# A change to a kernel

A Trainium2 kernel in raw Bass. Each change is traced through the code before it is run; then its result is given, and at the end why.

## The inputs

From the reference program:

~~~python
D_MODEL = 1024
BATCH = 1
SEQ = 1024
DEPTH = 1
HEAD_DIM = 64
N_Q_HEADS = 8
N_KV_HEADS = 2
Q_PER_KV = N_Q_HEADS // N_KV_HEADS
ATTN_WIDTH = N_Q_HEADS * HEAD_DIM
KV_WIDTH = N_KV_HEADS * HEAD_DIM
WINDOW = 128
ATTN_BLOCK = 128
N_BUCKETS = 32
MAX_DISTANCE = 128
GMLP_GROUPS = 8
GMLP_GROUP_DIM = 64
GMLP_WIDTH = GMLP_GROUPS * GMLP_GROUP_DIM
GMLP_CHUNK = 128
N_BRANCH = 2
IN_WIDTH = ATTN_WIDTH + 2 * KV_WIDTH + 2 * GMLP_WIDTH + N_BRANCH * D_MODEL
PEER_HEADS = 8
PEER_NKEYS = 128
PEER_N_EXPERTS = PEER_NKEYS * PEER_NKEYS
PEER_KEY_DIM = 256
PEER_HALF = PEER_KEY_DIM // 2
PEER_TOPK = 16
PEER_TOKEN_BLOCK = 128
EPS = 1e-6
NEG_INF = -1e30
kernel_name = "hybrid_swa_gmlp_peer_block"
_drawn_inputs = setup_inputs
def setup_inputs(seed: int = 0) -> dict:
    key = jax.random.key(seed)
    ks = jax.random.split(key, 20)
    f32 = jnp.float32
    L, D = DEPTH, D_MODEL
    nrm = lambda k, shape, scale: jax.random.normal(k, shape, f32) * scale
    return {
        "x": nrm(ks[0], (BATCH, SEQ, D), 1.0),
        "mix_norm_w": 1.0 + nrm(ks[1], (L, D), 0.02),
        "w_in": nrm(ks[2], (L, D, IN_WIDTH), D ** -0.5),
        "rel_bias": nrm(ks[3], (N_BUCKETS, N_Q_HEADS), 0.3),
        "attn_sinks": nrm(ks[4], (L, N_Q_HEADS), 0.5),
        "w_branch_attn": nrm(ks[5], (L, ATTN_WIDTH, D), ATTN_WIDTH ** -0.5),
        "gmlp_ln_w": 1.0 + nrm(ks[6], (L, GMLP_WIDTH), 0.02),
        "gmlp_ln_b": nrm(ks[7], (L, GMLP_WIDTH), 0.02),
        "gmlp_w_s": nrm(ks[8], (L, GMLP_GROUPS, GMLP_CHUNK, GMLP_CHUNK), GMLP_CHUNK ** -0.5),
        "gmlp_b_s": 1.0 + nrm(ks[9], (L, GMLP_GROUPS, GMLP_CHUNK), 0.1),
        "w_branch_gmlp": nrm(ks[10], (L, GMLP_WIDTH, D), GMLP_WIDTH ** -0.5),
        "w_out": nrm(ks[11], (L, D, D), D ** -0.5),
        "ffn_norm_w": 1.0 + nrm(ks[12], (L, D), 0.02),
        "peer_w_q": nrm(ks[13], (L, D, PEER_HEADS * PEER_KEY_DIM), D ** -0.5),
        "peer_keys_1": nrm(ks[14], (L, PEER_NKEYS, PEER_HALF), PEER_HALF ** -0.5),
        "peer_keys_2": nrm(ks[15], (L, PEER_NKEYS, PEER_HALF), PEER_HALF ** -0.5),
        "peer_u": nrm(ks[16], (L, PEER_N_EXPERTS, D), D ** -0.5),
        "peer_v": nrm(ks[17], (L, PEER_N_EXPERTS, D), PEER_HEADS ** -0.5),
        "final_norm_w": 1.0 + nrm(ks[18], (D,), 0.02),
    }
def setup_inputs(seed=0):
    import zlib
    import numpy as np
    out = dict(_drawn_inputs(seed))
    spreads = {}
    factors = {'attn_sinks': 8.0,
     'gmlp_ln_w': 13.036,
     'gmlp_ln_b': 12.83,
     'final_norm_w': 8.393,
     'rel_bias': 2.966,
     'ffn_norm_w': 3.121}
    for name, (base, spread) in spreads.items():
        noise = np.random.default_rng([zlib.crc32(name.encode()), seed]).standard_normal(out[name].shape)
        drawn = base * np.exp(spread * noise) if base else spread * noise
        out[name] = __import__('jax').numpy.asarray(drawn.astype(out[name].dtype))
    for name, factor in factors.items():
        out[name] = (out[name] * factor).astype(out[name].dtype)
    return out
~~~

## The kernel

This version passes the check below. Parts that the changes do not touch are left out, as marked.

~~~python
from contextlib import ExitStack
import numpy as np
import concourse.bass as bass
from concourse import mybir
ALU = mybir.AluOpType
ACT = mybir.ActivationFunctionType
AX = mybir.AxisListType
F32 = mybir.dt.float32
F32R = mybir.dt.float32r
U32 = mybir.dt.uint32
P = 128
D = 1024
SEQ = 1024
TILES = SEQ // P
KO = D // P
HEADS = 8
# ... lines 17 to 19 left out
WB = WIDTH // P
BUCKETS = 32
MAX_DISTANCE = 128
EPS = 1e-6
NEG_INF = -1e30
GROUP = 512
GROUPS = SEQ // GROUP
GT = GROUP // P
BANKS = 4
SLOTS = 8
CHUNK = D
STAGES = 4
# ... lines 32 to 39 stand in the diff
N_GV = N_GU + WB
N_GATE = N_GV + GT
# ... lines 42 to 47 stand in the diff
TOPK = 16
RING = 8
# ... lines 50 to 69 stand in the diff
E_FINW = E_FFNW + D
E_IOTA = E_FINW + D
EXP_COLS = E_IOTA + TOPK
class Chain:
    def __init__(self, eng, sem):
        self.eng, self.sem, self.n = eng, sem, 0
    def mark(self, ins):
        self.n += 1
        return ins.then_inc(self.sem, 1)
    def wait(self):
        self.eng.wait_ge(self.sem, self.n)
    def step(self, ins):
        self.mark(ins)
        self.wait()
# ... lines 84 to 90 stand in the diff
        def sem(name):
            return ctx.enter_context(nc.semaphore(name))
        x = sb("x", [P, GT, D])
        hT_high = sb("hT_high", [P, KO, GROUP], F32R)
        hT_low = sb("hT_low", [P, KO, GROUP], F32R)
        qT = sb("qT", [P, WB, GROUP])
        kT = sb("kT", [P, P + GROUP])
        vtok = sb("vtok", [P, GT + 1, P])
        guv = sb("guv", [P, 2 * WB * GROUP])
        guT = guv[:, 0:WB * GROUP].rearrange("p (b t) -> p b t", b=WB)
        gv = guv[:, WB * GROUP:].rearrange("p (t m) -> p t m", t=GT)
        merged = guv[:].rearrange("p (t k m) -> p t k m", t=GT, k=KO)
        gates = sb("gates", [P, 2 * KO, GROUP])
# ... lines 104 to 107 left out
        stage = sb("stage", [P, STAGES, CHUNK])
        w_high = sb("w_high", [P, SPLITS, CHUNK], F32R)
        w_low = sb("w_low", [P, SPLITS, CHUNK], F32R)
        par = sb("par", [P, MIX_COLS])
        bias_own = sb("bias_own", [P, HEADS, P])
        bias_prev = sb("bias_prev", [P, HEADS, P])
        before_first = sb("before_first", [P, 1])
        probs = sb("probs", [P, HEADS * P + HEADS])
        pt_own = sb("pt_own", [P, HEADS, P])
        pt_prev = probs[:, 0:HEADS * P].rearrange("p (h i) -> p h i", h=HEADS)
# ... lines 118 to 126 left out
        ln_rstd = sb("ln_rstd", [P, GT])
        eps = sb("eps", [P, 1])
        bank = ctx.enter_context(nc.psum_tensor("bank", [P, BANKS, GROUP], F32))
        logits = ctx.enter_context(nc.psum_tensor("logits", [P, HEADS, 2 * P], F32))
        lflat = logits[:].rearrange("p h j -> p (h j)")
        ptT = lflat[:, 0:HEADS * P].rearrange("p (h i) -> p h i", h=HEADS)
# ... lines 133 to 139 stand in the diff
        high_ready = sem("high_ready")
        split_ready = sem("split_ready")
        split_free = sem("split_free")
        hT_ready = sem("hT_ready")
        consts_set = sem("consts_set")
        rms_ready = sem("rms_ready")
        hn_ready = sem("hn_ready")
        product_done = sem("product_done")
        act_taken = sem("act_taken")
        dve_taken = sem("dve_taken")
        rel_done = sem("rel_done")
        bias_ready = sem("bias_ready")
        carry_ready = sem("carry_ready")
# ... lines 153 to 156 left out
        shifted_ready = sem("shifted_ready")
        exp_done = sem("exp_done")
        probs_ready = sem("probs_ready")
        pt_done = sem("pt_done")
        pt_masked = sem("pt_masked")
        pv_done = sem("pv_done")
# ... lines 163 to 174 stand in the diff
            nth = s // STAGES
            if s % STAGES < QKV_CHUNKS - STAGES:
                return g * (2 * ROUNDS) + (r * 2 + nth)
# ... lines 178 to 247 stand in the diff
                    return [w[:, n % SPLITS, :].rearrange(shape, **dims) for w in (w_high, w_low)]
                used = []
                def release(ins):
                    if used:
                        used.pop()
                        ins.then_inc(split_free, 1)
                def three(out, stationary, moving, start, stop):
                    first = pe.matmul(out, stationary[0], moving[0], start=start, stop=False)
                    pe.matmul(out, stationary[0], moving[1], start=False, stop=False)
                    return first, pe.matmul(out, stationary[1], moving[0], start=False, stop=stop)
                def rows_of_weights(n, r, s):
                    w = chunk_in(r, s, "p (k m) -> p k m", k=KO)
                    bank_free(n)
                    for k in range(KO):
                        first, last = three(bank[:, n % BANKS, :], [a[:, k, :] for a in w],
                                            [hT_high[:, k, :], hT_low[:, k, :]], k == 0, k == KO - 1)
                        if k == 0:
# ... lines 265 to 280 stand in the diff
                def tokens(k, t):
                    return [a[:, k, t * P:(t + 1) * P] for a in (hT_high, hT_low)]
                w = chunk_in(0, WB + 1, "p (k m) -> p k m", k=KO)
                bank_free(N_V)
                for t in range(GT):
                    for k in range(KO):
                        first, last = three(bank[:, N_V % BANKS, t * P:(t + 1) * P], tokens(k, t), [a[:, k, :] for a in w],
# ... lines 288 to 290 left out
                last.then_inc(product_done, 1)
# ... lines 292 to 294 left out
                for c in range(4):
                    w = chunk_in(1, WB + c, "p (k m) -> p k m", k=2)
                    for t in range(GT):
                        if c == 0:
                            bank_free(N_GV + t)
                        for k in range(2):
                            first, last = three(bank[:, (N_GV + t) % BANKS, :], tokens(2 * c + k, t), [a[:, k, :] for a in w],
                                                c == 0 and k == 0, c == 3 and k == 1)
                            if t == 0 and k == 0:
                                release(first)
                        if c == 3:
# ... lines 306 to 311 stand in the diff
                        pe.wait_ge(branch_in, g * 2 * GT + 2 * t)
                    for h in range(HEADS):
                        kv, b = h // WB, h % WB
                        rows = slice(kv * HD, (kv + 1) * HD)
                        last = pe.matmul(logits[:, h, :], qT[rows, b, t * P:(t + 1) * P], kT[rows, t * P:(t + 2) * P],
                                         start=True, stop=True)
# ... lines 318 to 325 stand in the diff
                        if h == 0:
                            release(last)
                    last.then_inc(pt_done, 1)
                    pe.wait_ge(vln_ready, g * GT + t + 1)
                    for q in range(HEADS):
# ... lines 331 to 343 stand in the diff
                    for br, src in enumerate(((attnT_high, attnT_low), (gmlpT_high, gmlpT_low))):
                        n = N_BRANCH + 2 * m + br
                        bank_free(n)
                        for k in range(WB):
                            first, last = three(bank[:, n % BANKS, :], [a[:, br, k, :] for a in w], [a[:, k, :] for a in src],
                                                k == 0, k == WB - 1)
                            if br == 0 and k == 0:
# ... lines 351 to 358 stand in the diff
            act.wait_ge(consts_set, 1)
            squares = lflat[:, HEADS * P:]
            def norm(g, t):
                act.wait_ge(x_loaded[t], 16 * g + 16)
# ... lines 363 to 371 stand in the diff
                    return bank[:, n % BANKS, :]
                def high(n):
                    if n >= CHUNKS:
                        return
                    r, s = divmod(n if n < QKV_CHUNKS else n + SLOTS - QKV_CHUNKS, SLOTS)
                    act.wait_ge(stage_loaded[s % STAGES], stage_loads(g, r, s) * 16 + 16)
                    act.wait_ge(split_free, g * CHUNKS + (n + 1))
# ... lines 379 to 389 stand in the diff
                act.wait_ge(carry_ready, g + 1)
                act.activation(kT[:, P:], product(N_K), ACT.Copy).then_inc(act_taken, 1)
                high(WB + 2)
# ... lines 393 to 399 stand in the diff
                for c in range(WB, SLOTS - 1):
                    high(QKV_CHUNKS + c + 2)
                for t in range(GT):
                    act.activation(gv[:, t, :], product(N_GV + t), ACT.Gelu_apprx_tanh).then_inc(act_taken, 1)
                high(QKV_CHUNKS + SLOTS + 1)
                act.wait_ge(ln_var, g + 1)
# ... lines 406 to 412 stand in the diff
                        act.activation(gates[:, n, :], product(N_GATE + n), ACT.Sigmoid).then_inc(act_taken, 1)
# ... lines 414 to 445 stand in the diff
            sinks = par[:, C_SINK:C_SINK + HEADS]
            pm = probs[:, 0:HEADS * P].rearrange("p (h j) -> p h j", h=HEADS)
            psink = probs[:, HEADS * P:]
            def over_keys(a):
                return a.unsqueeze(2).to_broadcast([P, HEADS, P])
            def norm(g, t):
                dve.wait_ge(rms_ready, g * GT + t + 1)
# ... lines 453 to 468 stand in the diff
                chain.wait()
                for t in range(GT):
                    last = dve.bn_aggr(mv[:, t, :], stats[:, t, :])
                last.then_inc(ln_var, 1)
                dve.wait_ge(ln_std_ready, g + 1)
                step(dve.reciprocal(ln_rstd[:], ln_std[:]))
                for t in range(GT):
# ... lines 476 to 478 left out
                    dve.tensor_tensor(gv[:, t, :], gv[:, t, :], lnb, ALU.add).then_inc(vln_ready, 1)
                for t in range(GT):
# ... lines 481 to 491 left out
                    dve.tensor_tensor(pm, pm, over_keys(top[:]), ALU.subtract).then_inc(shifted_ready, 1)
# ... lines 493 to 496 left out
                    dve.tensor_tensor(pm, pm, over_keys(rden[:]), ALU.mult).then_inc(probs_ready, 1)
                    dve.wait_ge(pt_done, g * GT + t + 1)
                    chain.mark(dve.tensor_tensor(pt_own[:], ptT, own01, ALU.mult))
                    dve.tensor_tensor(pt_prev, ptT, prev01, ALU.mult).then_inc(pt_masked, 1)
                    cols = slice(t * P, (t + 1) * P)
                    dve.wait_ge(sg_done, g * GT + t + 1)
                    gated = gv[:, t, :].rearrange("p (b i) -> p b i", b=WB)
                    step(dve.tensor_tensor(gated, sg, bs, ALU.add))
                    step(dve.tensor_tensor(gated, gated, guT[:, :, cols], ALU.mult))
                    step(dve.tensor_copy(gmlpT_high[:, :, cols], gated))
                    dve.tensor_tensor(gmlpT_low[:, :, cols], gated, gmlpT_high[:, :, cols].bitcast(F32),
                                      ALU.subtract).then_inc(branch_in, 1)
                    dve.wait_ge(pv_done, g * GT + t + 1)
# ... lines 510 to 518 stand in the diff
                        n = N_BRANCH + 2 * m + br
# ... lines 520 to 532 stand in the diff
            return ctx.enter_context(nc.sbuf_tensor(name, shape, dt))
        def sem(name):
            return ctx.enter_context(nc.semaphore(name))
        wout = sb("wout", [P, KO, D])
        mt = sb("mt", [P, KO, P])
        wq = sb("wq", [P, PH, KO, 2 * NKEYS])
        rows = sb("rows", [P, RING, 2 * D])
        par = sb("epar", [P, EXP_COLS])
# ... lines 541 to 563 left out
        gate = sb("gate", [P, 2, TOPK])
# ... lines 565 to 575 left out
        turned = ctx.enter_context(nc.psum_tensor("turned", [P, KO, P], F32))
        mixed = ctx.enter_context(nc.psum_tensor("mixed", [P, 2, GROUP], F32))
        query = ctx.enter_context(nc.psum_tensor("query", [P, 4 * P], F32))
        match = ctx.enter_context(nc.psum_tensor("match", [P, 4, NKEYS], F32))
        ident = par[:, E_IDENT:E_IDENT + P]
        params_in = sem("expert_params_in")
# ... lines 582 to 593 left out
        turned_done = sem("turned_done")
# ... lines 595 to 621 left out
        def _(sp):
            sp.dma_start(mt[:].rearrange("p k m -> p (k m)"), merged_in[0]).then_inc(mt_loaded, 16)
            for c in range(2):
                cols = slice(c * GROUP, (c + 1) * GROUP)
                sp.dma_start(wout[:, :, cols], w_out[:, :, cols]).then_inc(wout_in[c], 16)
            sp.dma_start(xt[:], x_in[0]).then_inc(xt_loaded, 16)
            sp.dma_start(par[:], exp_params).then_inc(params_in, 16)
            sp.dma_start(wq[:, 0:2], w_query[:, 0:2]).then_inc(wq_first_in, 16)
            sp.dma_start(wq[:, 2:PH], w_query[:, 2:PH]).then_inc(wq_in, 16)
            sp.sem_inc(x3_free, 1)
            with sp.Fori(0, TILES) as t:
                following = (t + 1) & (TILES - 1)
                sp.wait_ge(xt_free, t + 1)
                sp.sem_inc(xt_claimed, 1)
                sp.dma_start(xt[:], x_in[bass.ds(following, 1)].rearrange("t p d -> (t p) d")).then_inc(xt_loaded, 16)
                sp.dma_start(mt[:].rearrange("p k m -> p (k m)"), merged_in[bass.ds(following, 1)].rearrange(
                    "t p d -> (t p) d")).then_inc(mt_loaded, 16)
                sp.wait_ge(x3_ready, t + 1)
                sp.dma_start(out[bass.ds(t, 1)].rearrange("t p d -> (t p) d"), x3[:]).then_inc(out_stored, 16)
                sp.wait_ge(out_stored, 16 * t + 16)
                sp.sem_inc(x3_free, 1)
            sp.wait_ge(out_stored, 16 * TILES)
        @block.gpsimd
        def _(pool):
            with pool.Fori(0, TILES * PH // 2) as pair:
                for j in range(2):
                    i = pair * 2 + j
                    pool.wait_ge(index_ready, i + 1)
                    for k in range(TOPK):
                        s = k % RING
                        pool.wait_ge(row_free, i * TOPK + (k + 1))
                        pool.sem_inc(slot_claimed, 1)
# ... lines 654 to 658 left out
        def _(pe):
            pe.sem_inc(row_free, RING)
            def mix(t):
                pe.wait_ge(mt_loaded, 16 * t + 16)
                for c in range(2):
                    if isinstance(t, int):
                        pe.wait_ge(wout_in[c], 16)
                    for k in range(KO):
                        last = pe.matmul(mixed[:, c, :], mt[:, k, :], wout[:, k, c * GROUP:(c + 1) * GROUP],
                                         start=(k == 0), stop=(k == KO - 1))
                last.then_inc(mixed_done, 1)
            def turn(t):
                pe.wait_ge(hnext_ready, t + 1)
                for k in range(KO):
                    last = pe.transpose(turned[:, k, :], hnext[:, k * P:(k + 1) * P], ident)
                last.then_inc(turned_done, 1)
            def score(i, h):
                for k in range(KO):
                    w = wq[:, bass.ds(h, 1), k, :].rearrange("p h m -> p (h m)")
                    last = pe.matmul(query[:, 0:2 * P], h2T[:, k, :], w, start=(k == 0), stop=(k == KO - 1))
                last.then_inc(query_done, 1)
                pe.wait_ge(query_out, i + 1)
                for half in range(2):
                    last = pe.transpose(query[:, (2 + half) * P:(3 + half) * P], qtok[:, half * P:(half + 1) * P], ident)
                last.then_inc(qturn_done, 1)
                pe.wait_ge(qhT_ready, i + 1)
                for half in range(2):
                    keys = par[:, E_KEYS + half * NKEYS:E_KEYS + (half + 1) * NKEYS]
                    last = pe.matmul(match[:, half, :], qhT[:, half, :], keys, start=True, stop=True)
                last.then_inc(match_done, 1)
            def add_rows(i, slots):
                for k in slots:
                    s = k % RING
                    pe.wait_ge(diag_ready, i * TOPK + (k + 1))
                    for c in range(2):
                        last = pe.matmul(y[:, c, :], diag[:, s, :], rows[:, s, D + c * GROUP:D + (c + 1) * GROUP],
# ... lines 695 to 725 left out
        def _(act):
            chain = Chain(act, act_chain)
# ... lines 728 to 747 left out
            def gelus(i, j, batches):
                for b in batches:
                    cols = slice(b * BATCH, (b + 1) * BATCH)
# ... lines 751 to 763 left out
            with act.Fori(0, TILES) as t:
# ... lines 765 to 781 left out
                act.activation(rms3[:], ss3[:], ACT.Sqrt, bias=eps[:, 0:1], scale=1.0 / D).then_inc(rms3_ready, 1)
        @block.vector
        def _(dve):
            chain = Chain(dve, dve_chain)
            mark, step = chain.mark, chain.step
            dve.memset(eps[:], EPS).then_inc(consts_set, 1)
            dve.sem_inc(y_free, 1)
            dve.sem_inc(scores_free, 1)
            dve.wait_ge(params_in, 16)
            iota = par[:, E_IOTA:E_IOTA + TOPK]
            def residual(t):
                dve.wait_ge(xt_loaded, 16 * t + 16)
                dve.wait_ge(mixed_done, t + 1)
                dve.tensor_tensor(xt[:], xt[:], mixed[:].rearrange("p c m -> p (c m)"), ALU.add).then_inc(x2_ready, 1)
            def norm_in(t):
# ... lines 797 to 800 left out
                dve.sem_inc(hnext_ready, 1)
            def top(values, spare_values, found, places, sets):
                for c in range(sets):
                    mark(dve.max(found[c][:, 0:8], values[c]))
                chain.wait()
# ... lines 806 to 808 left out
                chain.wait()
                for c in range(sets):
                    mark(dve.max(found[c][:, 8:16], spare_values[c]))
                chain.wait()
                for c in range(sets):
                    mark(dve.max_index(places[c][:, 8:16], found[c][:, 8:16], spare_values[c]))
                chain.wait()
            def best_of_sets(i):
                dve.wait_ge(scores_ready, i + 1)
                dve.sem_inc(scores_seen, 1)
                top([scores[:, c, :] for c in range(2)], [rest[:, c, :] for c in range(2)],
                    [val[:, c, :] for c in range(2)], [ind[:, c, :] for c in range(2)], 2)
                dve.sem_inc(scores_free, 1)
            def best_of_sums():
# ... lines 823 to 827 left out
                dve.sem_inc(best_ready, 1)
            def indices(j):
# ... lines 830 to 837 left out
                dve.scalar_tensor_tensor(out=index[:, j, :], in0=picked[:, 0, :], scalar=float(NKEYS), in1=picked[:, 1, :],
                                         op0=ALU.mult, op1=ALU.add).then_inc(index_ready, 1)
# ... lines 840 to 843 left out
            def diagonals(i, j, b):
                dve.wait_ge(gelu_ready, i * BATCHES + (b + 1))
                for k in range(b * BATCH, (b + 1) * BATCH):
                    dve.tensor_scalar(diag[:, k % RING, :], ident, gelu[:, j, k:k + 1], gate[:, j, k:k + 1],
                                      ALU.mult, ALU.mult).then_inc(diag_ready, 1)
            def head(i, j, following=None):
                for b in range(BATCHES):
                    for k in range(b * BATCH, (b + 1) * BATCH):
                        dve.wait_ge(row_landed[k % RING], 16 * (TOPK // RING) * i + 16 * (k // RING + 1))
                        u = rows[:, k % RING, 0:D]
                        last = dve.tensor_tensor_reduce(out=u, in0=u, in1=hcur[:], scale=1.0,
                                                        scalar=0.0, op0=ALU.mult, op1=ALU.add, accum_out=dots[:, j, k:k + 1])
                    last.then_inc(dots_ready, 1)
# ... lines 857 to 878 left out
            with dve.Fori(0, TILES) as t:
# ... lines 880 to 889 left out
                dve.scalar_tensor_tensor(out=x3[:], in0=x3[:], scalar=rstd3[:, 0:1], in1=par[:, E_FINW:E_FINW + D],
                                         op0=ALU.mult, op1=ALU.mult).then_inc(x3_ready, 1)
                chain.restart()
def distance_buckets():
    n = np.arange(P)
    exact = BUCKETS // 2
    large = exact + (np.log(np.maximum(n, 1) / exact) / np.log(MAX_DISTANCE / exact) * (BUCKETS - exact)).astype(np.int32)
    return np.where(n < exact, n, np.minimum(large, BUCKETS - 1))
def mixer_params(a):
    par = np.zeros((P, MIX_COLS), np.float32)
    i = np.arange(P)
    par[:, C_MIXW:C_SINK] = a["mix_norm_w"][0]
    par[:, C_SINK:C_LNW] = a["attn_sinks"][0]
# ... lines 903 to 916 stand in the diff
    q0, k0, v0, gu0, gv0, g0 = np.cumsum([0, WIDTH, KV_HEADS * HD, KV_HEADS * HD, WIDTH, WIDTH])
    chunks = np.zeros((ROUNDS * SLOTS, P, CHUNK), np.float32)
    def blocks(w):
        return w.reshape(KO, P, -1, P).transpose(2, 1, 0, 3).reshape(-1, P, CHUNK)
    def pairs(w):
        return w.reshape(KO // 2, 2, P, GROUP).transpose(0, 2, 1, 3).reshape(-1, P, CHUNK)
# ... lines 923 to 934 left out
    par = np.zeros((P, EXP_COLS), np.float32)
# ... lines 936 to 942 left out
def kernel(**inputs):
    import concourse.bacc as _bacc
    from concourse.bass_utils import run_bass_kernel_spmd as _run
    a = {k: np.asarray(v) for k, v in inputs.items()}
    arrays = {
# ... lines 948 to 953 stand in the diff
        "exp_params": expert_params(a),
    }
# ... lines 956 to 963 stand in the diff
    return r.results[0]["out"]
~~~

## The check

Each version is built for the chip and then run in the instruction-level simulator with its race detector on. The run must end, and the outputs must be finite and agree with the reference within bounds. A version can fail by a data race, a semaphore race, a deadlock, NaN or inf, wrong values, a read of memory that it has not written, or a refusal by the build. The simulator fills memory that was never written with NaN and refuses most reads of bytes that still belong to an earlier tile.

## Change 1, to the kernel above

~~~diff
--- before.py
+++ after.py
@@ -32,8 +32,7 @@
 SPLITS = 2
 QKV_CHUNKS = WB + 2
 ROUNDS = 5
-N_HT = 0
-N_Q = N_HT + KO
+N_Q = 0
 N_K = N_Q + WB
 N_V = N_K + 1
 N_GU = N_V + 1
@@ -42,6 +41,7 @@
 N_BRANCH = N_GATE + 2 * KO
 N_ALL = N_BRANCH + 2 * KO
 GATES_PER_TILE = 2 * KO // GT
+TURN_FROM = 2
 CHUNKS = ROUNDS * SLOTS - (SLOTS - QKV_CHUNKS)
 PH = 8
 NKEYS = 128
@@ -50,20 +50,22 @@
 BATCH = 2
 BATCHES = TOPK // BATCH
 LOWEST = -3.0e38
-C_MIXW = 0
+C_IDENT = 0
+C_MIXW = C_IDENT + P
 C_SINK = C_MIXW + D
 C_LNW = C_SINK + HEADS
 C_LNB = C_LNW + WIDTH
 C_BS = C_LNB + WIDTH
 C_WS = C_BS + WB * P
-C_IDENT = C_WS + HEADS * P
-C_OWN01 = C_IDENT + P
+C_OWN01 = C_WS + HEADS * P
 C_PREV01 = C_OWN01 + P
 C_OWNNEG = C_PREV01 + P
 C_PREVNEG = C_OWNNEG + P
-C_DIST = C_PREVNEG + P
-C_REL = C_DIST + 2 * P
-MIX_COLS = C_REL + HEADS
+MIX_COLS = C_PREVNEG + P
+R_DIST = 0
+R_REL = R_DIST + 2 * P
+R_FLIP = R_REL + HEADS
+REL_COLS = R_FLIP + P
 E_KEYS = 0
 E_IDENT = E_KEYS + 2 * NKEYS
 E_FFNW = E_IDENT + P
@@ -84,7 +86,7 @@
     def restart(self):
         self.eng.sem_clear(self.sem)
         self.n = 0
-def mixer_block(nc, x_in, weights, mix_params, merged_out):
+def mixer_block(nc, x_in, weights, mix_params, rel_params, rel_table, merged_out):
     with ExitStack() as ctx:
         def sb(name, shape, dt=F32):
             return ctx.enter_context(nc.sbuf_tensor(name, shape, dt))
@@ -133,7 +135,20 @@
         pv = lflat[:, HEADS * P:HEADS * P + WB * P].rearrange("p (b i) -> p b i", b=WB)
         sg = lflat[:, HEADS * P + WB * P:HEADS * P + 2 * WB * P].rearrange("p (b i) -> p b i", b=WB)
         ident = par[:, C_IDENT:C_IDENT + P]
+        turned = lflat[:, 0:D].rearrange("p (k m) -> p k m", k=KO)
+        rel_par = gates[:, 0, :][:, 0:REL_COLS]
+        by_distance = gates[0:HEADS, 1, :][:, 0:2 * P]
+        hankel = gates[:, 2:4, :].rearrange("p a b -> p (a b)").rearrange("p (h j) -> p h j", h=HEADS)
+        rel = lflat[:, 0:HEADS * P]
         params_in = sem("params_in")
+        late_params_in = sem("late_params_in")
+        rel_params_in = sem("rel_params_in")
+        table_done = sem("table_done")
+        table_out = sem("table_out")
+        table_stored = sem("table_stored")
+        hankel_in = sem("hankel_in")
+        turned_done = sem("x_turned")
+        hT_high_ready = sem("hT_high_ready")
         x_loaded = [sem(f"x_loaded{t}") for t in range(GT)]
         x_claimed = sem("x_claimed")
         stage_loaded = [sem(f"stage_loaded{s}") for s in range(STAGES)]
@@ -163,12 +178,15 @@
         sg_done = sem("sg_done")
         branch_in = sem("branch_in")
         merged_ready = sem("merged_ready")
-        banks_free = sem("banks_free")
         merged_stored = sem("merged_stored")
-        merged_free = sem("merged_free")
+        store_claimed = sem("store_claimed")
         dve_chain = sem("dve_chain")
         act_chain = sem("act_chain")
         block = ctx.enter_context(nc.Block())
+        def run_groups(eng, group):
+            with eng.Fori(0, GROUPS - 1) as g:
+                group(g, False)
+            group(GROUPS - 1, True)
         def chunk_number(r, s):
             return r * SLOTS + s - (0 if isinstance(r, int) and r == 0 else SLOTS - QKV_CHUNKS)
         def stage_loads(g, r, s):
@@ -178,70 +196,94 @@
             return g * (2 * ROUNDS - 1) + (r * 2 + nth - (1 if r > 0 else 0))
         @block.sync
         def _(sp):
+            sp.dma_start(rel_par, rel_params).then_inc(rel_params_in, 16)
             for t in range(GT):
                 sp.dma_start(x[:, t, :], x_in[t]).then_inc(x_loaded[t], 16)
-            sp.dma_start(par[:], mix_params).then_inc(params_in, 16)
-            sp.sem_inc(merged_free, 1)
+                if t == 0:
+                    sp.dma_start(par[:, 0:C_SINK], mix_params[:, 0:C_SINK]).then_inc(params_in, 16)
             def stage_free(g, n):
                 sp.wait_ge(split_ready, g * CHUNKS + (n + 1))
-            with sp.Fori(0, GROUPS) as g:
-                for s in range(QKV_CHUNKS):
+            def group(g, last):
+                for s in range(STAGES, QKV_CHUNKS):
                     stage_free(g, s)
                     sp.dma_start(stage[:, s % STAGES, :], weights[s]).then_inc(stage_loaded[s % STAGES], 16)
                 for s in range(SLOTS):
                     stage_free(g, chunk_number(1, s) + (SLOTS - QKV_CHUNKS if s < QKV_CHUNKS - STAGES else 0))
                     sp.dma_start(stage[:, s % STAGES, :], weights[SLOTS + s]).then_inc(stage_loaded[s % STAGES], 16)
-                with sp.Fori(2, ROUNDS - 1) as r:
+                if not last:
+                    sp.wait_ge(hT_ready, g * (2 * GT) + 2 * GT)
+                    sp.sem_inc(x_claimed, 1)
+                    for t in range(GT):
+                        sp.dma_start(x[:, t, :], x_in[bass.ds((g + 1) * GT + t, 1)].rearrange(
+                            "t p d -> (t p) d")).then_inc(x_loaded[t], 16)
+                with sp.Fori(2, ROUNDS) as r:
                     for s in range(SLOTS):
                         chunk = sp.snap(r * SLOTS + s)
                         stage_free(g, chunk_number(r, s))
                         sp.dma_start(stage[:, s % STAGES, :], weights[bass.ds(chunk, 1)].rearrange(
                             "c p d -> (c p) d")).then_inc(stage_loaded[s % STAGES], 16)
-                sp.wait_ge(hT_ready, g * (2 * GT) + 2 * GT)
-                sp.sem_inc(x_claimed, 1)
-                for t in range(GT):
-                    sp.dma_start(x[:, t, :], x_in[bass.ds(((g + 1) & (GROUPS - 1)) * GT + t, 1)].rearrange(
-                        "t p d -> (t p) d")).then_inc(x_loaded[t], 16)
-                for s in range(SLOTS):
-                    stage_free(g, chunk_number(ROUNDS - 1, s))
-                    sp.dma_start(stage[:, s % STAGES, :], weights[(ROUNDS - 1) * SLOTS + s]).then_inc(
-                        stage_loaded[s % STAGES], 16)
-                first_tile = sp.snap(g * GT)
-                sp.wait_ge(merged_ready, g * KO + KO)
-                sp.dma_start(merged_out[bass.ds(first_tile, GT)].rearrange("t p d -> p t d"),
-                             guv[:].rearrange("p (t d) -> p t d", t=GT)).then_inc(merged_stored, 16)
-                sp.wait_ge(merged_stored, 16 * g + 16)
-                sp.sem_inc(merged_free, 1)
-            for t in range(GT):
-                sp.wait_ge(x_loaded[t], 16 * (GROUPS + 1))
+                if not last:
+                    for s in range(STAGES):
+                        stage_free(g + 1, s)
+                        sp.dma_start(stage[:, s, :], weights[s]).then_inc(stage_loaded[s], 16)
+            for s in range(STAGES):
+                sp.dma_start(stage[:, s, :], weights[s]).then_inc(stage_loaded[s], 16)
+            sp.dma_start(par[:, C_SINK:], mix_params[:, C_SINK:]).then_inc(late_params_in, 16)
+            run_groups(sp, group)
         @block.gpsimd
         def _(pool):
-            pool.sem_inc(split_ready, STAGES)
-            with pool.Fori(0, GROUPS) as g:
+            pool.sem_inc(merged_stored, 16)
+            pool.wait_ge(table_out, 1)
+            pool.dma_start(rel_table[:, 0:2 * P], by_distance).then_inc(table_stored, 16)
+            pool.wait_ge(table_stored, 16)
+            pool.dma_start(hankel, bass.AP(rel_table.tensor, 0, [[1, P], [2 * P, HEADS], [1, P]])).then_inc(hankel_in, 16)
+            def group(g, last):
                 for r in range(ROUNDS):
                     for s in range(QKV_CHUNKS if r == 0 else SLOTS):
                         n = chunk_number(r, s)
                         pool.wait_ge(high_ready, g * CHUNKS + (n + 1))
                         pool.tensor_tensor(w_low[:, n % SPLITS, :], stage[:, s % STAGES, :],
                                            w_high[:, n % SPLITS, :].bitcast(F32), ALU.subtract).then_inc(split_ready, 1)
+                first_tile = g * GT if last else pool.snap(g * GT)
+                pool.wait_ge(merged_ready, g * KO + KO)
+                pool.sem_inc(store_claimed, 1)
+                pool.dma_start(merged_out[bass.ds(first_tile, GT)].rearrange("t p d -> p t d"),
+                               guv[:].rearrange("p (t d) -> p t d", t=GT)).then_inc(merged_stored, 16)
+            run_groups(pool, group)
+            pool.wait_ge(merged_stored, 16 * (GROUPS + 1))
         @block.tensor
         def _(pe):
             pe.sem_inc(split_free, SPLITS)
+            pe.wait_ge(rel_params_in, 16)
+            pe.matmul(bank[0:HEADS, BANKS - 1, 0:2 * P], rel_par[0:BUCKETS, R_REL:R_REL + HEADS],
+                      rel_par[0:BUCKETS, R_DIST:R_DIST + 2 * P], start=True, stop=True).then_inc(table_done, 1)
+            def turn(g, t):
+                pe.wait_ge(hn_ready, g * GT + (t + 1))
+                for half in range(2):
+                    if t > 0:
+                        pe.wait_ge(hT_ready, g * (2 * GT) + 2 * t - 1 + half)
+                    for k in range(half * WB, (half + 1) * WB):
+                        last = pe.transpose(turned[:, k, :], x[:, t, k * P:(k + 1) * P], ident)
+                    last.then_inc(turned_done, 1)
             pe.wait_ge(params_in, 16)
-            rel = lflat[:, 0:HEADS * P].rearrange("p (j h) -> p j h", j=P)
-            for j in range(P):
-                last = pe.matmul(rel[:, j, :], par[0:BUCKETS, C_DIST + P - j:C_DIST + 2 * P - j],
-                                 par[0:BUCKETS, C_REL:C_REL + HEADS], start=True, stop=True)
+            for t in range(GT):
+                turn(0, t)
+            pe.wait_ge(table_out, 1)
+            pe.wait_ge(hankel_in, 16)
+            for c in range(2):
+                pe.wait_ge(hT_ready, 2 * GT - 1 + c)
+                last = pe.matmul(rel[:, c * GROUP:(c + 1) * GROUP], rel_par[:, R_FLIP:R_FLIP + P],
+                                 hankel[:, c * WB:(c + 1) * WB, :], start=True, stop=True)
             last.then_inc(rel_done, 1)
-            with pe.Fori(0, GROUPS) as g:
+            def group(g, final):
                 def bank_free(n):
-                    m = n - BANKS
-                    if m >= N_BRANCH:
-                        pe.wait_ge(dve_taken, g * (N_ALL - N_BRANCH) + (m - N_BRANCH + 1))
-                    elif m >= N_Q:
-                        pe.wait_ge(act_taken, g * N_BRANCH + (m + 1))
-                    elif m >= 0:
-                        pe.wait_ge(hT_ready, g * (2 * GT) + (m + 1))
+                    if n < BANKS:
+                        before = N_ALL - 1 - (N_ALL - 1 - n) % BANKS
+                        pe.wait_ge(dve_taken, g * (N_ALL - N_BRANCH) + (before - N_ALL + 1 + BANKS))
+                    elif n - BANKS >= N_BRANCH:
+                        pe.wait_ge(dve_taken, g * (N_ALL - N_BRANCH) + (n - N_BRANCH + 1))
+                    else:
+                        pe.wait_ge(act_taken, g * N_BRANCH + (n - BANKS + 1))
                 def chunk_in(r, s, shape, **dims):
                     n = chunk_number(r, s)
                     pe.wait_ge(split_ready, g * CHUNKS + (n + 1 + STAGES))
@@ -265,16 +307,6 @@
                             release(first)
                     last.then_inc(product_done, 1)
                     used.append(n)
-                pe.wait_ge(banks_free, g + 1)
-                for t in range(GT):
-                    pe.wait_ge(hn_ready, g * GT + t + 1)
-                    for half in range(2):
-                        n = N_HT + 2 * t + half
-                        bank_free(n)
-                        for k in range(WB):
-                            cols = slice((half * WB + k) * P, (half * WB + k + 1) * P)
-                            last = pe.transpose(bank[:, n % BANKS, k * P:(k + 1) * P], x[:, t, cols], ident)
-                        last.then_inc(product_done, 1)
                 pe.wait_ge(hT_ready, g * (2 * GT) + 2 * GT)
                 for b in range(WB + 1):
                     rows_of_weights(N_Q + b, 0, b)
@@ -306,6 +338,10 @@
                             last.then_inc(product_done, 1)
                     used.append(N_GV + c)
                 for t in range(GT):
+                    gate_products = range(GATES_PER_TILE * t, GATES_PER_TILE * (t + 1))
+                    def gate(c):
+                        c = gate_products[c]
+                        rows_of_weights(N_GATE + c, 2 + c // SLOTS, c % SLOTS)
                     pe.wait_ge(act_taken, g * N_BRANCH + (N_V + 1))
                     pe.wait_ge(bias_ready, 1)
                     if t > 0:
@@ -318,8 +354,8 @@
                         if h == 0:
                             release(last)
                     last.then_inc(logits_done, 1)
-                    for c in range(GATES_PER_TILE * t, GATES_PER_TILE * (t + 1)):
-                        rows_of_weights(N_GATE + c, 2 + c // SLOTS, c % SLOTS)
+                    gate(0)
+                    gate(1)
                     pe.wait_ge(probs_ready, g * GT + t + 1)
                     for h in range(HEADS):
                         last = pe.transpose(ptT[:, h, :], probs[:, h * P:(h + 1) * P], ident)
@@ -331,13 +367,17 @@
                         last = pe.matmul(sg[(q % 2) * HD:(q % 2 + 1) * HD, q // 2, :], gv[:, t, q * HD:(q + 1) * HD],
                                          par[:, C_WS + q * P:C_WS + (q + 1) * P], start=True, stop=True)
                     last.then_inc(sg_done, 1)
+                    gate(2)
                     pe.wait_ge(pt_masked, g * GT + t + 1)
                     for h in range(HEADS):
                         kv, b = h // WB, h % WB
                         cols = slice(kv * HD, (kv + 1) * HD)
-                        pe.matmul(pv[cols, b, :], vtok[:, t, cols], pt_prev[:, h, :], start=True, stop=False)
+                        first = pe.matmul(pv[cols, b, :], vtok[:, t, cols], pt_prev[:, h, :], start=True, stop=False)
+                        if h == 0:
+                            release(first)
                         last = pe.matmul(pv[cols, b, :], vtok[:, t + 1, cols], pt_own[:, h, :], start=False, stop=True)
                     last.then_inc(pv_done, 1)
+                    gate(3)
                 pe.wait_ge(branch_in, g * 2 * GT + 2 * GT)
                 for m in range(KO):
                     w = chunk_in(4, m, "p (b k m) -> p b k m", b=2, k=WB)
@@ -351,8 +391,12 @@
                                 release(first)
                         last.then_inc(product_done, 1)
                     used.append(m)
-                pe.wait_ge(product_done, g * N_ALL + N_ALL)
-                pe.sem_inc(split_free, 1)
+                    if not final and TURN_FROM <= m < TURN_FROM + GT:
+                        turn(g + 1, m - TURN_FROM)
+                if not final:
+                    pe.wait_ge(product_done, g * N_ALL + N_ALL)
+                    pe.sem_inc(split_free, 1)
+            run_groups(pe, group)
         @block.scalar
         def _(act):
             chain = Chain(act, act_chain)
@@ -363,9 +407,17 @@
                 chain.step(act.activation(squares, x[:, t, :], ACT.Square, accum_out=ss[:, t:t + 1]))
                 act.activation(rms[:, t:t + 1], ss[:, t:t + 1], ACT.Sqrt, bias=eps[:, 0:1],
                                scale=1.0 / D).then_inc(rms_ready, 1)
+            def hT_high_part(g, t):
+                for half in range(2):
+                    act.wait_ge(turned_done, g * (2 * GT) + 2 * t + half + 1)
+                    part = slice(half * WB, (half + 1) * WB)
+                    act.activation(hT_high[:, part, t * P:(t + 1) * P], turned[:, part, :], ACT.Copy).then_inc(hT_high_ready, 1)
             for t in range(GT):
                 norm(0, t)
-            with act.Fori(0, GROUPS) as g:
+                if t > 0:
+                    hT_high_part(0, t - 1)
+            hT_high_part(0, GT - 1)
+            def group(g, final):
                 chain.restart()
                 def product(n):
                     act.wait_ge(product_done, g * N_ALL + (n + 1))
@@ -379,11 +431,6 @@
                     act.activation(w_high[:, n % SPLITS, :], stage[:, s % STAGES, :], ACT.Copy).then_inc(high_ready, 1)
                 high(0)
                 high(1)
-                for t in range(GT):
-                    for half in range(2):
-                        act.activation(hT_high[:, half * WB:(half + 1) * WB, t * P:(t + 1) * P],
-                                       product(N_HT + 2 * t + half).rearrange("p (k m) -> p k m", k=WB),
-                                       ACT.Copy).then_inc(act_taken, 1)
                 for b in range(WB):
                     act.activation(qT[:, b, :], product(N_Q + b), ACT.Copy, scale=HD ** -0.5).then_inc(act_taken, 1)
                     high(b + 2)
@@ -393,7 +440,7 @@
                 act.activation(vtok[:, 1:, :], product(N_V).rearrange("p (t m) -> p t m", t=GT),
                                ACT.Copy).then_inc(act_taken, 1)
                 high(WB + 3)
-                act.wait_ge(merged_free, g + 1)
+                act.wait_ge(merged_stored, 16 * g + 16)
                 for b in range(WB):
                     act.activation(guT[:, b, :], product(N_GU + b), ACT.Gelu_apprx_tanh).then_inc(act_taken, 1)
                     high(QKV_CHUNKS + b + 2)
@@ -406,7 +453,7 @@
                 act.activation(ln_std[:], mv[:, :, 1], ACT.Sqrt, bias=eps[:, 0:1]).then_inc(ln_std_ready, 1)
                 for t in range(GT):
                     for c in range(GATES_PER_TILE):
-                        if c == GATES_PER_TILE // 2:
+                        if c == 1:
                             act.wait_ge(shifted_ready, g * GT + t + 1)
                             act.activation(probs[:], probs[:], ACT.Exp).then_inc(exp_done, 1)
                         n = GATES_PER_TILE * t + c
@@ -414,32 +461,27 @@
                         high(chunk_number(2, 0) + n + 2)
                 for m in range(KO - 2):
                     high(chunk_number(4, 0) + m + 2)
+                    if final:
+                        continue
                     if m == 0:
                         act.wait_ge(branch_in, g * (2 * GT) + 2 * GT)
                     if m < GT:
                         norm(g + 1, m)
+                    if TURN_FROM <= m < TURN_FROM + GT:
+                        hT_high_part(g + 1, m - TURN_FROM)
+            run_groups(act, group)
         @block.vector
         def _(dve):
             chain = Chain(dve, dve_chain)
             step = chain.step
             dve.memset(eps[:], EPS).then_inc(consts_set, 1)
-            dve.sem_inc(banks_free, 1)
+            dve.sem_inc(dve_taken, BANKS)
+            dve.wait_ge(table_done, 1)
+            dve.tensor_copy(by_distance, bank[0:HEADS, BANKS - 1, 0:2 * P]).then_inc(table_out, 1)
             chain.mark(dve.memset(kT[:, 0:P], 0.0))
             chain.mark(dve.memset(before_first[:], NEG_INF))
             dve.memset(vtok[:, 0, :], 0.0).then_inc(carry_ready, 1)
             dve.wait_ge(params_in, 16)
-            ws = par[:, C_WS:C_WS + HEADS * P].rearrange("p (g t) -> p g t", g=HEADS)
-            own01 = par[:, C_OWN01:C_OWN01 + P].unsqueeze(1).to_broadcast([P, HEADS, P])
-            prev01 = par[:, C_PREV01:C_PREV01 + P].unsqueeze(1).to_broadcast([P, HEADS, P])
-            chain.mark(dve.tensor_tensor(ws, ws, own01, ALU.mult))
-            dve.wait_ge(rel_done, 1)
-            rel = lflat[:, 0:HEADS * P].rearrange("p (j h) -> p h j", j=P)
-            chain.mark(dve.tensor_tensor(bias_own[:], rel, par[:, C_OWNNEG:C_OWNNEG + P].unsqueeze(1).to_broadcast([P, HEADS, P]), ALU.add))
-            dve.tensor_tensor(bias_prev[:], rel, par[:, C_PREVNEG:C_PREVNEG + P].unsqueeze(1).to_broadcast([P, HEADS, P]),
-                              ALU.add).then_inc(bias_ready, 1)
-            dve.wait_ge(bias_ready, 1)
-            chain.wait()
-            chain.restart()
             lnw = par[:, C_LNW:C_LNW + WIDTH]
             lnb = par[:, C_LNB:C_LNB + WIDTH]
             bs = par[:, C_BS:C_BS + WB * P].rearrange("p (b t) -> p b t", b=WB)
@@ -453,16 +495,33 @@
                 step(dve.reciprocal(rstd[:, t:t + 1], rms[:, t:t + 1]))
                 dve.scalar_tensor_tensor(out=x[:, t, :], in0=x[:, t, :], scalar=rstd[:, t:t + 1], in1=par[:, C_MIXW:C_MIXW + D],
                                          op0=ALU.mult, op1=ALU.mult).then_inc(hn_ready, 1)
+            def hT_low_part(g, t):
+                for half in range(2):
+                    part = slice(half * WB, (half + 1) * WB)
+                    cols = slice(t * P, (t + 1) * P)
+                    dve.wait_ge(hT_high_ready, g * (2 * GT) + 2 * t + half + 1)
+                    dve.tensor_tensor(hT_low[:, part, cols], turned[:, part, :], hT_high[:, part, cols].bitcast(F32),
+                                      ALU.subtract).then_inc(hT_ready, 1)
             for t in range(GT):
                 norm(0, t)
+                if t > 0:
+                    hT_low_part(0, t - 1)
+            hT_low_part(0, GT - 1)
+            dve.wait_ge(params_in, 16)
+            dve.wait_ge(late_params_in, 16)
+            ws = par[:, C_WS:C_WS + HEADS * P].rearrange("p (g t) -> p g t", g=HEADS)
+            own01 = par[:, C_OWN01:C_OWN01 + P].unsqueeze(1).to_broadcast([P, HEADS, P])
+            prev01 = par[:, C_PREV01:C_PREV01 + P].unsqueeze(1).to_broadcast([P, HEADS, P])
+            chain.mark(dve.tensor_tensor(ws, ws, own01, ALU.mult))
+            dve.wait_ge(rel_done, 1)
+            rel_hj = rel.rearrange("p (h j) -> p h j", h=HEADS)
+            chain.mark(dve.tensor_tensor(bias_own[:], rel_hj, par[:, C_OWNNEG:C_OWNNEG + P].unsqueeze(1).to_broadcast([P, HEADS, P]), ALU.add))
+            dve.tensor_tensor(bias_prev[:], rel_hj, par[:, C_PREVNEG:C_PREVNEG + P].unsqueeze(1).to_broadcast([P, HEADS, P]),
+                              ALU.add).then_inc(bias_ready, 1)
+            dve.wait_ge(bias_ready, 1)
+            chain.wait()
             chain.restart()
-            with dve.Fori(0, GROUPS) as g:
-                for n in range(2 * GT):
-                    t, half = divmod(n, 2)
-                    part = (slice(None), slice(half * WB, (half + 1) * WB), slice(t * P, (t + 1) * P))
-                    dve.wait_ge(act_taken, g * N_BRANCH + (N_HT + n + 1))
-                    dve.tensor_tensor(hT_low[part], bank[:, (N_HT + n) % BANKS, :].rearrange("p (k m) -> p k m", k=WB),
-                                      hT_high[part].bitcast(F32), ALU.subtract).then_inc(hT_ready, 1)
+            def group(g, final):
                 for t in range(GT):
                     dve.wait_ge(act_taken, g * N_BRANCH + (N_GV + t + 1))
                     chain.mark(dve.bn_stats(stats[:, t, :], gv[:, t, :]))
@@ -510,9 +569,10 @@
                     step(dve.tensor_copy(attnT_high[:, :, cols], pv))
                     dve.tensor_tensor(attnT_low[:, :, cols], pv, attnT_high[:, :, cols].bitcast(F32),
                                       ALU.subtract).then_inc(branch_in, 1)
-                step(dve.tensor_copy(kT[:, 0:P], kT[:, GROUP:GROUP + P]))
-                step(dve.memset(before_first[:], 0.0))
-                dve.tensor_copy(vtok[:, 0, :], vtok[:, GT, :]).then_inc(carry_ready, 1)
+                if not final:
+                    step(dve.tensor_copy(kT[:, 0:P], kT[:, GROUP:GROUP + P]))
+                    step(dve.memset(before_first[:], 0.0))
+                    dve.tensor_copy(vtok[:, 0, :], vtok[:, GT, :]).then_inc(carry_ready, 1)
                 dve.wait_ge(act_taken, g * N_BRANCH + N_BRANCH)
                 for m in range(KO):
                     for br in range(2):
@@ -520,13 +580,15 @@
                         dve.wait_ge(product_done, g * N_ALL + (n + 1))
                         gate = gates[:, br * KO + m, :]
                         dve.tensor_tensor(gate, gate, bank[:, n % BANKS, :], ALU.mult).then_inc(dve_taken, 1)
-                    dve.wait_ge(dve_taken, g * (N_ALL - N_BRANCH) + (2 * m + 2))
+                    dve.wait_ge(dve_taken, g * (N_ALL - N_BRANCH) + (2 * m + 2 + BANKS))
                     dve.tensor_tensor(merged[:, :, m, :], gates[:, m, :].rearrange("p (t m) -> p t m", t=GT),
                                       gates[:, KO + m, :].rearrange("p (t m) -> p t m", t=GT), ALU.add).then_inc(merged_ready, 1)
-                    if m % 2 == 1:
-                        norm(g + 1, m // 2)
-                dve.sem_inc(banks_free, 1)
+                    if not final and m < GT:
+                        norm(g + 1, m)
+                    if not final and TURN_FROM <= m < TURN_FROM + GT:
+                        hT_low_part(g + 1, m - TURN_FROM)
                 chain.restart()
+            run_groups(dve, group)
 def expert_block(nc, x_in, merged_in, w_out, experts, w_query, exp_params, out):
     with ExitStack() as ctx:
         def sb(name, shape, dt=F32):
@@ -903,14 +965,19 @@
     par[:, C_LNW:C_LNB] = a["gmlp_ln_w"][0]
     par[:, C_LNB:C_BS] = a["gmlp_ln_b"][0]
     par[:, C_BS:C_WS] = np.repeat(a["gmlp_b_s"][0].reshape(WB, 2, P).transpose(1, 0, 2).reshape(2, WB * P), HD, axis=0)
-    par[:, C_WS:C_IDENT] = a["gmlp_w_s"][0].transpose(2, 0, 1).reshape(P, HEADS * P)
-    par[:, C_IDENT:C_OWN01] = np.eye(P)
+    par[:, C_WS:C_OWN01] = a["gmlp_w_s"][0].transpose(2, 0, 1).reshape(P, HEADS * P)
+    par[:, C_IDENT:C_MIXW] = np.eye(P)
     par[:, C_OWN01:C_PREV01] = i[:, None] <= i[None, :]
     par[:, C_PREV01:C_OWNNEG] = i[:, None] > i[None, :]
     par[:, C_OWNNEG:C_PREVNEG] = np.where(i[None, :] > i[:, None], NEG_INF, 0)
-    par[:, C_PREVNEG:C_DIST] = np.where(i[None, :] <= i[:, None], NEG_INF, 0)
-    par[:BUCKETS, C_DIST:C_REL] = distance_buckets()[np.arange(2 * P) % P][None] == np.arange(BUCKETS)[:, None]
-    par[:BUCKETS, C_REL:] = a["rel_bias"]
+    par[:, C_PREVNEG:] = np.where(i[None, :] <= i[:, None], NEG_INF, 0)
+    return par
+def rel_params(a):
+    par = np.zeros((P, REL_COLS), np.float32)
+    distance = (P - 1 - np.arange(2 * P)) % P
+    par[:BUCKETS, R_DIST:R_REL] = distance_buckets()[distance][None] == np.arange(BUCKETS)[:, None]
+    par[:BUCKETS, R_REL:R_FLIP] = a["rel_bias"]
+    par[:, R_FLIP:] = np.eye(P)[::-1]
     return par
 def mixer_weights(a):
     w_in = a["w_in"][0]
@@ -948,6 +1015,7 @@
         "x": a["x"][0].reshape(TILES, P, D),
         "weights": mixer_weights(a),
         "mix_params": mixer_params(a),
+        "rel_params": rel_params(a),
         "experts": np.ascontiguousarray(np.concatenate([a["peer_u"][0], a["peer_v"][0]], axis=1)),
         "w_out": np.ascontiguousarray(a["w_out"][0].reshape(KO, P, D).transpose(1, 0, 2)),
         "w_query": np.ascontiguousarray(a["peer_w_q"][0].reshape(KO, P, PH, 2 * NKEYS).transpose(1, 2, 0, 3)),
@@ -956,8 +1024,9 @@
     nc = _bacc.Bacc("TRN2", target_bir_lowering=False, num_devices=1)
     d = {n: nc.dram_tensor(f"in_{n}", v.shape, F32, kind="ExternalInput").ap() for n, v in arrays.items()}
     merged = nc.dram_tensor("merged_branches", (TILES, P, D), F32, kind="Internal").ap()
+    rel_table = nc.dram_tensor("rel_table", (HEADS, 2 * P), F32, kind="Internal").ap()
     out = nc.dram_tensor("out", (1, SEQ, D), F32, kind="ExternalOutput").ap()
-    mixer_block(nc, d["x"], d["weights"], d["mix_params"], merged)
+    mixer_block(nc, d["x"], d["weights"], d["mix_params"], d["rel_params"], rel_table, merged)
     expert_block(nc, d["x"], merged, d["w_out"], d["experts"], d["w_query"], d["exp_params"],
                  out[0].rearrange("(t p) d -> t p d", p=P))
     r = _run(nc, [{f"in_{n}": v for n, v in arrays.items()}], core_ids=[0])
~~~

### Trace

Step 1. Hunks in order, what each alters:
- Constants: `N_HT` goes, `N_Q = 0`; `C_IDENT` moves to the front; `R_*` columns are new (`REL_COLS` = 256+8+128 = 392).
- Views: `turned` (logits banks 0 and 1), `rel_par`, `by_distance` and `hankel` inside `gates`. New semaphores.
- `banks_free` and `merged_free` go; `run_groups` peels off the last group.
- SP: stages 0 to 3 are loaded before the groups, `x` earlier, the next group's first four stages at the end.
- Pool: the initial `split_ready` increment goes; a table round trip through DRAM and the merged store arrive.
- PE: one table matmul, `turn`, two rel matmuls, new `bank_free`, `gate(c)` placement, an extra `release`.
- ACT and DVE: `hT_high_part`, `hT_low_part`, `dve_taken` seeded with `BANKS`.
- Host: `rel_params`, `rel_table`.

Step 2. Is the bias table right? `rel_table[h, m]` holds distance (127 - m) mod 128. `hankel[p, h, j]` is element p + j of row h, at most 254 of 256. The flip matmul gives row 127 - i, so the distance is (i - j) mod 128, equal to the old `P - j + i` modulo 128. Each matmul writes 512 fp32 columns, one bank. The order is `table_done`, `table_out`, `table_stored`, `hankel_in`, each waited for. The Trainium skill's DMA page orders a dependent DMA only by the earlier one's completion semaphore, and `pool.wait_ge(table_stored, 16)` supplies that. The values and order hold.

Step 3. Does `gates` get overwritten early? ACT writes gate 0 after a product that PE issues behind `pe.wait_ge(bias_ready, 1)`, which follows `rel_done`. The last reader of `rel_par` and `hankel` is then finished.

Step 4. Bank counts: `N_BRANCH` = 30 and `N_ALL` = 46. For n = 0, `before` = 44 and the wait is 16g + 3. DVE gives 4 at the start, and product 44 is the fifteenth of its group, so 4 + 16(g - 1) + 15 = 16g + 3. For n = 2, `before` = 42 and both sides give 16g + 1. For n = 34 the wait is 16g + 5, the first branch product plus the seed. Bank 3 also holds the table matmul's output; PE waits for `table_out` before it enters a group. The counts agree.

Step 5. Are `turned` halves reused safely? `turn(0, 1)` waits for `hT_ready` 1 then 2, which DVE raises after it has read each half, itself after ACT. `squares` lies in logits banks 2 and 3. For the next group, the `turn` at m = 2 stands after the `branch_in` wait, when `ptT` has been consumed. The two rel matmuls wait for `hT_ready` 7 and 8. Each access is ordered by bank.

Step 6. `gate` placement: chunk 4t is released by gate 1's first matmul, chunk 4t+1 by the first probs transpose, chunk 4t+2 by the new `release(first)` in pv, and chunk 4t+3 by the next logits matmul or first branch product. ACT exponentiates at c == 1, before it waits for gate 1's product, so `probs_ready` can come. That ring closes by itself.

Step 7. Who now supplies the offset in `split_ready`? The old Pool stream began with `pool.sem_inc(split_ready, STAGES)`. The diff deletes that line, and the new Pool stream begins with `pool.sem_inc(merged_stored, 16)`. The remaining increment printed is `pool.tensor_tensor(w_low[...]...).then_inc(split_ready, 1)`, one per chunk. The Pool stream stands whole in the diff. A second seed elsewhere would have let the old SP overwrite stages early, so none can be assumed.

Both waits still count the offset:
- SP: `sp.wait_ge(split_ready, g * CHUNKS + (n + 1))`.
- PE: `pe.wait_ge(split_ready, g * CHUNKS + (n + 1 + STAGES))`.

With the seed, four plus one split let PE take chunk 0. Without it, PE's first `chunk_in(0, 0, ...)` waits for 5, which means that chunks 0 to 4 have been split.

Step 8. Can five splits occur? Stages 0 to 3 are loaded by SP without a wait. PE begins with `pe.sem_inc(split_free, SPLITS)`, so `split_free` = 2.

ACT runs `high(0)` (needs `split_free` 1) and `high(1)` (needs 2), so `high_ready` = 2. Pool splits chunks 0 and 1, giving `split_ready` = 2, and then waits for `high_ready` 3.

ACT next waits in `product(N_Q + 0)` for `product_done` 1, and `high(2)` stands behind that and needs `split_free` 3. PE gives neither, since its first weight product waits for `split_ready` 5. `release` fires only on a later product.

SP's first wait in the group is `stage_free(0, 4)`, for `split_ready` 5. Chunk 4 would have to be split before SP loads it, a second cycle alone. The preloading of stages 0 to 3 removes SP's need for a seed on the first loads of those stages only; its formula for chunk 4 still wants count 1 + 4, where one real split is the true condition.

Step 9. Does DVE break the ring? After its prologue it waits for `act_taken` 11, which ACT raises only after the products. It changes neither `split_ready` nor `split_free`. So PE, SP, ACT, Pool and DVE all stand still with `split_ready` at 2.

Step 10. Does something fail sooner? The prologue must get that far. SP loads `rel_par`, `x` tile 0 and `par[:, 0:C_SINK]`, which holds `ident` and the norm weights. ACT and DVE alternate `norm` and the hT parts with counts met in steps 4 and 5. `late_params_in` is raised by a DMA that SP issues before its first group wait. New operands are legal: PE writes PSUM, ACT and DVE read `turned` in PSUM, and Pool touches only SBUF and DRAM. No earlier fault shows.

Step 11. Weighing: the missing seed stops every schedule in the first group, before any weight product. No race found precedes it, and the rest of the change is consistent. The forecast is a hang: PE and SP wait for `split_ready` 5, which stays at 2.

Verdict before the run: it deadlocks (chance of passing: 3 in 100).

### Result

The version deadlocked.

~~~text
DeadlockException: Deadlock detected!
simulate(): machine quiescent with 30 timeline(s) still parked — deadlock:
  core 0 I-301: parked on SemWait { wait: SyncWait { sync_type: semaphore, id: 118, ant_name: Some("high_ready"), wait_mode: sem_ge_imm, wait_value: Some(3), wait_reg: None }, receive_overhead_ns: 35 }
  core 0 I-3116: parked on SemWait { wait: SyncWait { sync_type: semaphore, id: 125, ant_name: Some("product_done"), wait_mode: sem_ge_imm, wait_value: Some(1), wait_reg: None }, receive_overhead_ns: 8 }
  core 0 I-3574: parked on SemWait { wait: SyncWait { sync_type: semaphore, id: 126, ant_name: Some("act_taken"), wait_mode: sem_ge_imm, wait_value: Some(11), wait_reg: None }, receive_overhead_ns: 7 }
[cut]
~~~

## Trying a fix

Steps 7 to 9 found this fault. In the cut message, Pool waits for `high_ready` 3, ACT for `product_done` 1, DVE for `act_taken` 11. The deleted seed, which both `split_ready` waits still count, has to return; restoring it in Pool mends both together.

~~~diff
--- before.py
+++ after.py
@@ -233,4 +233,5 @@
         @block.gpsimd
         def _(pool):
+            pool.sem_inc(split_ready, STAGES)
             pool.sem_inc(merged_stored, 16)
             pool.wait_ge(table_out, 1)
~~~

PE takes chunk 0 after one split, and SP refills stage 0 for chunk 4 after that same split. At the group's end the seeded wait `(g + 1) * CHUNKS + 1` means chunk 34 of 38 is split, the last user of stage 0, so preloading stays safe. The remaining risk is a hidden fault in the later `turn` interleaving or the peeled group; the recounted banks, releases and `hT_ready` counts close, so passing is likely. Chance of passing: 90 in 100.

The patched version stopped with an error in the simulator.

~~~text
RuntimeError: Attempt to update semaphore #144 merged_stored in software dma but it must start at 0 and instead its value is 16
~~~

### A second try, on top of the first

The deadlock is gone, so the first cause held; a second fault that it hid now shows. `merged_stored` is incremented by Pool's DMA, a software one, and such a semaphore must start at 0. The change's `pool.sem_inc(merged_stored, 16)` makes its value 16 before the first `merged_out` store. The seed let ACT's `16 * g + 16` pass in group 0, in place of the old `merged_free` count. The Trainium skill's DMA page likewise asks for 0 at the first DMA use. A repair has to drop the seed and lower both waits that count it by 16: ACT's to `16 * g`, Pool's last to `16 * GROUPS`. No other printed line seeds a DMA semaphore: `table_stored` and `hankel_in` start at 0, and `split_ready` and `dve_taken` serve no DMA.

~~~diff
--- before.py
+++ after.py
@@ -234,5 +234,4 @@
         def _(pool):
             pool.sem_inc(split_ready, STAGES)
-            pool.sem_inc(merged_stored, 16)
             pool.wait_ge(table_out, 1)
             pool.dma_start(rel_table[:, 0:2 * P], by_distance).then_inc(table_stored, 16)
@@ -252,5 +251,5 @@
                                guv[:].rearrange("p (t d) -> p t d", t=GT)).then_inc(merged_stored, 16)
             run_groups(pool, group)
-            pool.wait_ge(merged_stored, 16 * (GROUPS + 1))
+            pool.wait_ge(merged_stored, 16 * GROUPS)
         @block.tensor
         def _(pe):
@@ -442,5 +441,5 @@
                                ACT.Copy).then_inc(act_taken, 1)
                 high(WB + 3)
-                act.wait_ge(merged_stored, 16 * g + 16)
+                act.wait_ge(merged_stored, 16 * g)
                 for b in range(WB):
                     act.activation(guT[:, b, :], product(N_GU + b), ACT.Gelu_apprx_tanh).then_inc(act_taken, 1)
~~~

Group 0 needs no earlier store, so ACT's wait for 0 passes at once. Group 1 waits for 16, the whole first store, before ACT rewrites `guv`. Each store follows ACT's wait through `merged_ready`, so its increments cannot race with that wait. Pool ends at 32 after two stores. What remains is a fault further on, since the first failing message came early in the run and the peeled group with its `turn` interleaving is still untested. Chance of passing: 88 in 100.

The patched version passed the check.

The run confirms that both faults are gone; the patched version was not run on a chip. Both counts fell with the seed, so the patch cures and gives up nothing. Neither "has to" in the two tries is strict. The `STAGES` offset could instead have been taken out of both `split_ready` waits, and a separate seeded count that no DMA increments, like the old `merged_free`, could have let ACT pass in group 0. One correction: "the peeled group with its `turn` interleaving" is false, since `if not final` keeps `turn` out of that group.

## Why change 1 failed

A wait written with an offset needs the increment that supplies it. The kernel before the change had `pool.sem_inc(split_ready, STAGES)` for this. The Trainium skill's page on hangs names unsatisfiable semaphore waits as a cause, so a chip would likely hang too (not run).

The second rule comes from the check's own refusal: a software DMA's semaphore takes no seed. Before, the seed sat on `merged_free`, which no DMA incremented, and `merged_stored` began at 0.

The trace in hindsight. The forecast of a hang was right. Step 7 decided it, by asking who still supplies the offset, and step 8 gave the ring. Steps 7, 8 and 9 hold.

Step 11 took the rest of the change to be consistent; the first try showed otherwise. Step 7 quoted `pool.sem_inc(merged_stored, 16)` as the new head of Pool's stream but looked only at what it displaced, not at the DMA that increments the same semaphore.

Where Pool, ACT and DVE parked settles step 10's doubt: the prologue, with the table round trip and the turns of group 0, ran through. The patched version's pass bears out the bank counts of step 4.

To carry over. When a change deletes an initial `sem_inc`, recompute the first wait on that semaphore on every engine without it. Preloading the first buffers does not replace the seed while the wait formulas still count it. For each initial `sem_inc` that a change adds, check also that no software DMA increments that semaphore.
